# A change to a kernel

A Trainium2 kernel in Tile for eight cores. Each change is traced through the code before it is run; then its result is given, and at the end why.

## The inputs

From the reference program:

~~~python
D_MODEL = 1024
BATCH = 1
SEQ = 512
DEPTH = 2
GRID_W = 64
CTX_LEN = 256
N_MIXERS = 2
EXPAND = 2
E_HY = EXPAND * D_MODEL
FILTER_EMB = 33
FILTER_WIDTH = 64
DECAY_TARGET = 1e-2
FAST_DECAY_PCT = 0.3
SLOW_DECAY_PCT = 1.5
MAX_DECAY = math.log(DECAY_TARGET) / FAST_DECAY_PCT
MIN_DECAY = math.log(DECAY_TARGET) / SLOW_DECAY_PCT
HEAD_DIM = 128
N_HEADS = (EXPAND * D_MODEL) // HEAD_DIM
N_KV = N_HEADS // 4
GROUP = N_HEADS // N_KV
QD = N_HEADS * HEAD_DIM
KVD = N_KV * HEAD_DIM
ROPE_AXIS_DIM = HEAD_DIM // 2
ROPE_THETA = 10000.0
Q_BLOCK = 128
EPS = 1e-6
kernel_name = "hybrid_hyena_gqa_prefix_dit"
_drawn_inputs = setup_float32
def setup_float32(seed: int = 0) -> dict:
    key = jax.random.key(0)
    ks = jax.random.split(key, 32)
    f32 = jnp.float32
    na = (DEPTH + 1) // 2
    nb = DEPTH // 2
    def nrm(k, shape, scale):
        return jax.random.normal(k, shape, f32) * scale
    return {
        "x": nrm(ks[0], (BATCH, SEQ, D_MODEL), 1.0),
        "c": nrm(ks[1], (BATCH, D_MODEL), 1.0),
        "ctx": nrm(ks[2], (BATCH, CTX_LEN, D_MODEL), 1.0),
        "c_ctx": nrm(ks[3], (D_MODEL,), 1.0),
        "norm_g": 1.0 + nrm(ks[4], (DEPTH, D_MODEL), 0.05),
        "ada_w": nrm(ks[5], (DEPTH, D_MODEL, 3 * D_MODEL), D_MODEL ** -0.5),
        "ada_b": nrm(ks[6], (DEPTH, 3 * D_MODEL), 0.02),
        "hy_w_in": nrm(ks[7], (na, D_MODEL, 4 * E_HY), D_MODEL ** -0.5),
        "hy_conv_w": nrm(ks[8], (na, 3, 3 * E_HY), 3 ** -0.5),
        "hy_conv_b": nrm(ks[9], (na, 3 * E_HY), 0.02),
        "hy_fw1": nrm(ks[10], (na, FILTER_EMB, FILTER_WIDTH), FILTER_EMB ** -0.5),
        "hy_fb1": nrm(ks[11], (na, FILTER_WIDTH), 0.02),
        "hy_fw2": nrm(ks[12], (na, FILTER_WIDTH, FILTER_WIDTH), FILTER_WIDTH ** -0.5),
        "hy_fb2": nrm(ks[13], (na, FILTER_WIDTH), 0.02),
        "hy_fw3": nrm(ks[14], (na, FILTER_WIDTH, FILTER_WIDTH), FILTER_WIDTH ** -0.5),
        "hy_fb3": nrm(ks[15], (na, FILTER_WIDTH), 0.02),
        "hy_fw4": nrm(ks[16], (na, FILTER_WIDTH, 2 * E_HY), FILTER_WIDTH ** -0.5),
        "hy_freq": 1.0 + nrm(ks[17], (na, FILTER_WIDTH), 0.05),
        "hy_d": nrm(ks[18], (na, E_HY), 0.5),
        "hy_w_out": nrm(ks[19], (na, E_HY, D_MODEL), E_HY ** -0.5),
        "at_w_in": nrm(ks[20], (nb, D_MODEL, 2 * QD + 2 * KVD), D_MODEL ** -0.5),
        "at_q_g": 1.0 + nrm(ks[21], (nb, HEAD_DIM), 0.05),
        "at_k_g": 1.0 + nrm(ks[22], (nb, HEAD_DIM), 0.05),
        "at_w_out": nrm(ks[23], (nb, QD, D_MODEL), QD ** -0.5),
    }
def setup_float32(seed=0):
    import zlib
    import numpy as np
    out = dict(_drawn_inputs(seed))
    spreads = {}
    factors = {'ctx': 3.006,
     'hy_conv_b': 4.311,
     'hy_fb1': 8.0,
     'hy_fb2': 8.0,
     'hy_fb3': 8.0,
     'hy_freq': 8.0,
     'at_q_g': 8.0,
     'at_k_g': 8.0}
    for name, (base, spread) in spreads.items():
        noise = np.random.default_rng([zlib.crc32(name.encode()), seed]).standard_normal(out[name].shape)
        drawn = base * np.exp(spread * noise) if base else spread * noise
        out[name] = __import__('jax').numpy.asarray(drawn.astype(out[name].dtype))
    for name, factor in factors.items():
        out[name] = (out[name] * factor).astype(out[name].dtype)
    return out
def setup_inputs():
    return {k: jnp.asarray(v).astype(jnp.bfloat16) for k, v in setup_float32(0).items()}
~~~

## The kernel

This version passes the check below. Parts that the changes do not touch are left out, as marked.

~~~python
import math
import numpy as np
import ml_dtypes
import concourse.bass as bass
from concourse import mybir
F32 = mybir.dt.float32
BF16 = mybir.dt.bfloat16
FP16 = mybir.dt.float16
ALU = mybir.AluOpType
AF = mybir.ActivationFunctionType
AX = mybir.AxisListType
GROUPS = [list(range(8))]
EPS = 1e-6
LENS = {"l": 512, "c": 256}
OWN = {"l": 64, "c": 32}
MAGIC = 12582912.0
TWO_PI = 6.283185
def input_shard_spec():
    a8 = ("core_a", "core_b", "hbm")
    return {
        "x": (None, a8, None),
        "ctx": (None, a8, None),
        "c": (None, a8),
        "c_ctx": (a8,),
        "ada_w": (None, a8, None),
    }
def _time_order(L):
    return np.concatenate([np.arange(0, L, 2), np.arange(1, L, 2)])
def _freq_order(L):
    lo = np.arange(L // 2)
    return np.concatenate([lo, L - 1 - lo])
def _consts():
    f8 = np.float64
# ... lines 34 to 36 left out
    deltas = np.abs(np.linspace(lo_d, hi_d, 2048, dtype=np.float32)).astype(f8)
    for L in (512, 256):
        t = _time_order(L)
        w = np.pi * (np.arange(L) + 0.5) / L
        wl = w[: L // 2]
        for fn in (np.cos, np.sin):
            m = fn(np.outer(t, wl)).reshape(L // 128, 128, L // 2).transpose(1, 0, 2)
            filt.append(m.reshape(128, -1))
        wf = w[_freq_order(L)]
        mm = np.arange(L // 2) + 0.5
        for fn in (np.cos, np.sin):
            m = fn(np.outer(mm, wf))
            fwd.append(m.reshape(L // 256, 128, L).transpose(1, 0, 2).reshape(128, -1))
            inv.append(m.T.reshape(L // 128, 128, L // 2).transpose(1, 0, 2).reshape(128, -1))
        tl = np.linspace(0.0, 1.0, L, dtype=np.float32).astype(f8)
        dec.append(np.exp(-tl[t][:, None] * deltas[None]).reshape(L // 128, 128, 2048).transpose(1, 0, 2))
        ang = 2.0 * np.pi * np.arange(L) / L
        fr = np.linspace(1e-4, 15, 16, dtype=np.float32).astype(f8)
        z = np.concatenate([tl[:, None], np.cos(np.outer(ang, fr)), -np.sin(np.outer(ang, fr))], 1)
        zt.append(z[t].T)
    f16 = np.float16
    for i, L in ((0, 512), (2, 256)):
        hw = (L // 256) * (L // 2)
        filt.append(-filt[i][:, hw:])
        filt.append(-filt[i + 1][:, :hw])
    filt = np.concatenate(filt, 1).astype(f16)
    fwd = np.concatenate(fwd, 1).astype(f16)
# ... lines 64 to 69 stand in the diff
    ra, ca = np.outer(row, fi), np.outer(col, fi)
    cs = np.concatenate([np.cos(ra)] * 2 + [np.cos(ca)] * 2, 1)
    sn = np.concatenate([-np.sin(ra), np.sin(ra), -np.sin(ca), np.sin(ca)], 1)
    rope = np.stack([cs, sn], 0).reshape(2, 4, 128, 128).transpose(2, 0, 1, 3)
    ident = np.eye(128)
    return dict(filt=filt, fwd=fwd, inv=inv, dec=dec, z2=z2, ident=ident.astype(f16), rope=rope.reshape(128, -1).astype(f16))
def kernel(tc, ins, outs):
    nc = tc.nc
    K = _consts()
    dram = {k: nc.inline_tensor(np.ascontiguousarray(v), name="k_" + k) for k, v in K.items()}
    pid = nc.sync.partition_id()
    kvp = pid // 2
    SYNC = mybir.DependencyInfo(mybir.DependencyClass.Sync, mybir.DependencyReason.DATA)
    from contextlib import ExitStack
    with ExitStack() as st:
# ... lines 85 to 91 left out
        def S(shape, dt, name):
            return sb.tile(shape, dt, name=name)
        def T(shape, dt, name):
            return cur_pool[0].tile(shape, dt, name=name)
# ... lines 96 to 99 left out
        def W(shape, dt, tag, bufs=2):
            return cur_pool[0].tile(shape, dt, name=uniq(tag), tag=tag, bufs=bufs)
        def V16(tag, bufs=1):
            return W([128, 1024], FP16, tag, bufs)
        def V3(tag, a, b, bufs=1):
            return V16(tag, bufs)[:, 0:a * b].rearrange("p (a b) -> p a b", a=a)
        def PMM():
            return pp[0].tile([128, 512], F32, name=uniq("mm"), tag="mm", bufs=nmm[0])
        def PBIG():
            return pp[0].tile([128, 2, 512], F32, name=uniq("big"), tag="big", bufs=2)
        def PTP(dt=FP16):
            return pp[0].tile([128, 1024], dt, name=uniq("tp"), tag="tp", bufs=2)
        ET = mybir.EngineType
        st.enter_context(tc.manual_schedule(engines={ET.PE, ET.DVE, ET.Activation, ET.Pool, ET.SP}))
        def gather(every, mine, pattern, kw):
            with tc.collective(replica_groups=GROUPS, shared_outs=[every], sems=1) as cc:
                (recv,) = cc.sems
                inc = cc.remote_dma_broadcast_einops(every, mine, remote_sem=recv, **{kw: pattern})
                cc.wait_inc(recv, inc, acquire=[every])
        bq = []
        def bulk(out, in_, after=None):
            i = nc.sync.dma_start(out=out, in_=in_)
            if len(bq) >= 2:
                tc.add_manual_dep(i.ins, bq[-2].ins.name, SYNC, reason="pace loads")
            if after is not None:
                tc.add_manual_dep(i.ins, after.ins.name, SYNC, reason="pace loads")
            bq.append(i)
            return i
        warm = S([128, 4], F32, "warm")
        nc.vector.memset(warm[:], 0.0)
        xt = S([96, 1024], BF16, "xt")
# ... lines 131 to 150 stand in the diff
        for i, n in enumerate(["hy_freq", "hy_fb1", "hy_fb2", "hy_fb3"]):
# ... lines 152 to 170 stand in the diff
            nc.sync.dma_start(
                out=rowsB[NW + 6 * j:NW + 6 * j + 6, :],
                in_=ins["hy_conv_w"][0, j, :].rearrange("(s q) -> s q", s=3)[:, bass.ds(pid * 256, 256)].rearrange("s (h p) -> s h p", p=128))
        nc.sync.dma_start(
# ... lines 175 to 180 stand in the diff
        nc.vector.memset(mhalf[:], -0.5)
        h3 = T([128, 384], FP16, "h3")
        hz = T([128, 128], FP16, "hz")
# ... lines 184 to 191 stand in the diff
                nc.tensor.matmul(ps[:, 0:256], lhsT=zeros[:, 0:128], rhs=zeros[:], start=True, stop=True)
        def rsqrt(out, ss, n, p, w, name):
            v = S([128, w], F32, "v" + name)
            nc.vector.tensor_scalar(out=v[0:p, :], in0=ss, scalar1=1.0 / n, scalar2=EPS, op0=ALU.mult, op1=ALU.add)
            nc.gpsimd.tensor_tensor(out=out, in0=v[0:p, :], in1=mhalf[0:p, 0:w], op=ALU.pow)
        junk = S([128, 128], BF16, "junk")
# ... lines 198 to 227 stand in the diff
        def ada_mm(i):
            ps = PMM()
# ... lines 230 to 248 stand in the diff
        def sin_layer(ps, i, out):
            r = W([128, 384], F32, "sr", 1)
# ... lines 251 to 263 stand in the diff
                return sin_layer(ps[:, 0:384], i, None)
# ... lines 265 to 307 stand in the diff
        bulk(filt[:], dram["filt"][:, :])
        rope_ = S([128, 1024], FP16, "rope")
        bulk(rope_[:], dram["rope"][:, :])
        load_win(0)
        fwd = T([128, 2560], FP16, "fwd")
        bulk(fwd[:], dram["fwd"][:, :])
        inv = T([128, 2560], FP16, "inv")
        bulk(inv[:], dram["inv"][:, :])
        adaw.append(W([128, 3072], BF16, "adaw", 1))
        for q in range(2):
            bulk(adaw[1][:, 1536 * q:1536 * q + 1536], ins["ada_w"][1, :, 1536 * q:1536 * q + 1536])
        wout = [S([128, 16, 1024], BF16, "wout0"), None]
        def load_wout(i, name, after=None):
            v = ins[name][0, :, :].rearrange("(r h p) d -> p h r d", p=128, h=2)
            w = wout[i][:].rearrange("p (r h) d -> p h r d", h=2)
            for h in range(2):
                for q in range(4):
                    bulk(w[:, h, 2 * q:2 * q + 2, :], v[:, h, 2 * q:2 * q + 2, :], after)
        load_wout(0, "hy_w_out")
        wqkv = S([128, 8, 512], BF16, "wqkv")
        wz = S([128, 8, 256], BF16, "wz")
        aw = ins["at_w_in"][0, :, :].rearrange("(k p) n -> p k n", p=128)
        bulk(wqkv[:, :, 0:256], aw[:, :, bass.ds(pid * 256, 256)])
        bulk(wqkv[:, :, 256:384], aw[:, :, bass.ds(kvp * 128 + 2048, 128)])
        bulk(wqkv[:, :, 384:512], aw[:, :, bass.ds(kvp * 128 + 2560, 128)])
        bulk(wz[:], aw[:, :, bass.ds(pid * 256 + 3072, 256)])
# ... lines 334 to 340 stand in the diff
        SD = W([128, 3072], FP16, "sd", 1)[:].rearrange("p (t a b) -> p t a b", t=6, a=2)
        AM = W([128, 1536], FP16, "am", 1)[:].rearrange("p (t b) -> p t b", t=6)
        def filter_taps(tiles):
            for t in tiles:
                hf = t // 3
                a, b = 64 * hf, 64 * hf + 64
                c0 = 128 * (t % 3)
                edge = t in (0, 4)
                ps = PMM()
                nc.tensor.matmul(ps[:], lhsT=h3[a:b, c0:c0 + 128], rhs=w4s[a:b, :, :].rearrange("p a b -> p (a b)"), start=True, stop=not edge)
                if edge:
                    nc.tensor.matmul(ps[:], lhsT=hz[a:b, :], rhs=w4c[a:b, :, :].rearrange("p a b -> p (a b)"), start=False, stop=True)
                nc.vector.tensor_tensor(out=SD[:, t, :, :], in0=ps[:].rearrange("p (a b) -> p a b", a=2),
                                        in1=dect[:, t, :].unsqueeze(1).to_broadcast([128, 2, 256]), op=ALU.mult)
        def filter_abs(tiles):
            for t in tiles:
                ab = W([128, 2, 256], FP16, "ab")
# ... lines 358 to 362 left out
        def spectrum(s):
# ... lines 364 to 369 left out
            for fl in range(nl):
                for cs in range(2):
                    ps = PMM()
# ... lines 373 to 383 left out
                    nc.scalar.copy(Kx[:, fl, :, :].rearrange("p a b -> p (a b)"), ps[:])
            SPEC[s] = [Kr, Ki]
        def l1norm(s):
# ... lines 387 to 389 left out
            ps = PMM()
# ... lines 391 to 395 left out
            nc.vector.tensor_scalar(out=il[:], in0=ps[:, 0:2], scalar1=float(L), scalar2=None, op0=ALU.mult)
            nc.vector.reciprocal(il[:], il[:])
            SPEC[s].append(il)
        def proj(s, seg, h):
            L = LENS[s]
            ps = PMM()
            for k in range(8):
                nc.tensor.matmul(ps[:, 0:L], lhsT=win[seg][:, k, 128 * h:128 * h + 128], rhs=hsl(s, k), start=(k == 0), stop=(k == 7))
            return ps
        def half(tag, L, bufs):
            return W([128, 512], FP16, tag, bufs)[:, 0:L]
        def conv(s, seg, ps2):
            L = LENS[s]
            o = [half("cv", L, 4) for _ in range(2)]
            wc = [[colsB[:, NW + 6 * j + 2 * seg + h:NW + 6 * j + 2 * seg + h + 1] for j in range(3)] for h in range(2)]
            for h in range(2):
                b = colsB[:, NV + 2 * seg + h:NV + 2 * seg + h + 1]
                nc.scalar.activation(out=o[h], in_=ps2[h][:, 0:L], func=AF.Identity, bias=b, scale=wc[h][1])
            for h in range(2):
                nc.vector.scalar_tensor_tensor(out=o[h][:, 1:L], in0=ps2[h][:, 0:L - 1], scalar=wc[h][0], in1=o[h][:, 1:L], op0=ALU.mult, op1=ALU.add)
            for h in range(2):
                nc.vector.scalar_tensor_tensor(out=o[h][:, 0:L - 1], in0=ps2[h][:, 1:L], scalar=wc[h][2], in1=o[h][:, 0:L - 1], op0=ALU.mult, op1=ALU.add)
            return o
        HY = {}
        UD = {}
        def make_u(s, x1, vv):
# ... lines 422 to 425 left out
            for h in range(2):
                nc.vector.tensor_tensor(out=u[h][:], in0=x1[h], in1=vv[h], op=ALU.mult)
            for h in range(2):
                rev = u[h][:, 0:H][:, ::-1]
                nc.vector.tensor_tensor(out=eo[h][:, 0, :], in0=u[h][:, H:L], in1=rev, op=ALU.add)
                nc.vector.tensor_tensor(out=eo[h][:, 1, :], in0=u[h][:, H:L], in1=rev, op=ALU.subtract)
            HY[s] = [u, eo]
        def turn_u(s):
# ... lines 434 to 436 left out
            eoT_ = V16("eoT")
            eoT = eoT_[:, 0:nm * 512].rearrange("p (e m c) -> p e m c", e=2, m=nm)
            tp = PTP()
            for h in range(2):
                for e in range(2):
                    for m in range(nm):
                        j = ((e * nm + m) * 2 + h) * 128
                        nc.tensor.transpose(tp[:, j:j + 128], eo[h][:, e, 128 * m:128 * m + 128], id16)
            nc.scalar.copy(eoT_[:, 0:nm * 512], tp[:, 0:nm * 512])
            HY[s][1] = eoT
# ... lines 447 to 452 left out
        def conv_gate(s, seg, ps2):
            L = LENS[s]
            o = [half("cx", L, 2) for _ in range(2)]
            for h in range(2):
                wc = [colsB[:, NW + 6 * j + 2 * seg + h:NW + 6 * j + 2 * seg + h + 1] for j in range(3)]
                b = colsB[:, NV + 2 * seg + h:NV + 2 * seg + h + 1]
                nc.scalar.activation(out=o[h], in_=ps2[h][:, 0:L], func=AF.Identity, bias=b, scale=wc[1])
                if h == 1:
                    nc.vector.scalar_tensor_tensor(out=o[h][:, 1:L], in0=ps2[h][:, 0:L - 1], scalar=wc[0], in1=o[h][:, 1:L], op0=ALU.mult, op1=ALU.add)
                    nc.vector.scalar_tensor_tensor(out=o[h][:, 0:L - 1], in0=ps2[h][:, 1:L], scalar=wc[2], in1=o[h][:, 0:L - 1], op0=ALU.mult, op1=ALU.add)
# ... lines 463 to 467 left out
                nc.gpsimd.tensor_tensor(out=o[h][:, 1:L], in0=o[h][:, 1:L], in1=ta[:, 1:L], op=ALU.add)
                nc.gpsimd.tensor_tensor(out=o[h][:, 0:L - 1], in0=o[h][:, 0:L - 1], in1=tb[:, 0:L - 1], op=ALU.add)
            return o
        def gate(s, x0, sz):
            L = LENS[s]
            x0g = [half("x0g", L, 2) for h in range(2)]
            for h in range(2):
                nc.vector.tensor_tensor(out=x0g[h], in0=x0[h], in1=sz[h], op=ALU.mult)
            HY[s].append(x0g)
        def skip(s):
            L = LENS[s]
            ud = [half("cv", L, 4) for _ in range(2)]
            for h in range(2):
                nc.vector.tensor_scalar(out=ud[h], in0=HY[s][0][h][:], scalar1=colsB[:, ND + h:ND + h + 1], scalar2=None, op0=ALU.mult)
            UD[s] = ud
        def fft_fwd(s):
            L = LENS[s]
            nf, nm = L // 128, L // 256
            eoT = HY[s][1]
            Kr, Ki = SPEC[s][:2]
            fo = FOFF[s]
            Y = T([128, nf, 2, 256], BF16, "Y" + s)
            for f in range(nf):
                ps = PMM()
                for e in range(2):
                    for m in range(nm):
                        c0 = fo + e * nm * L + m * L + f * 128
                        nc.tensor.matmul(ps[:, 256 * e:256 * e + 256], lhsT=fwd[:, c0:c0 + 128], rhs=eoT[:, e, m, :], start=(m == 0), stop=(m == nm - 1))
                U = W([128, 2, 256], BF16, "U")
                nc.scalar.copy(U[:].rearrange("p a b -> p (a b)"), ps[:])
                m1 = W([128, 2, 256], BF16, "m1")
                m2 = W([128, 2, 256], BF16, "m2")
                nc.vector.tensor_tensor(out=m1[:], in0=U[:], in1=Kr[:, f % (nf // 2), f // (nf // 2), :].unsqueeze(1).to_broadcast([128, 2, 256]), op=ALU.mult)
                nc.vector.tensor_tensor(out=m2[:], in0=U[:, ::-1, :], in1=Ki[:, f % (nf // 2), f // (nf // 2), :].unsqueeze(1).to_broadcast([128, 2, 256]), op=ALU.mult)
                nc.vector.tensor_tensor(out=Y[:, f, 0, :], in0=m1[:, 0, :], in1=m2[:, 0, :], op=ALU.subtract)
                nc.vector.tensor_tensor(out=Y[:, f, 1, :], in0=m1[:, 1, :], in1=m2[:, 1, :], op=ALU.add)
            HY[s].append(Y)
        def fft_out(s):
            L = LENS[s]
            HY[s].append([S([128, L], FP16, "g_%d%s" % (h, s)) for h in range(2)])
        def fft_inv(s, h):
# ... lines 509 to 511 left out
            _, _, Y, x0g, g = HY[s]
# ... lines 513 to 515 left out
            ps = PMM()
# ... lines 517 to 520 left out
            ys = W([128, 512], FP16, "ys")
            nc.scalar.activation(out=ys[:, 0:L], in_=ps[:, 0:L], func=AF.Identity, scale=il[:, h:h + 1])
            yy = W([128, 512], FP16, "yy")
            nc.vector.tensor_tensor(out=yy[:, H:L], in0=ys[:, 0:H], in1=ys[:, H:L], op=ALU.add)
            nc.vector.tensor_tensor(out=yy[:, 0:H][:, ::-1], in0=ys[:, 0:H], in1=ys[:, H:L], op=ALU.subtract)
            nc.vector.tensor_tensor(out=yy[:, 0:L], in0=yy[:, 0:L], in1=ud[h], op=ALU.add)
            nc.vector.tensor_tensor(out=g[h][:], in0=yy[:, 0:L], in1=x0g[h], op=ALU.mult)
            return g
        def a2a_half(g, s, name):
            ev = S([128, 8, OWN[s]], FP16, name)
            gather(ev[:], g, "R p (S t) -> S p R t", "rearrange")
            return ev
        def out_half(ps, gA, w, s, h, ks=(0, 8)):
            n = OWN[s]
# ... lines 535 to 540 left out
        def residual(ps, md, s, base, out):
            n = OWN[s]
            v_ = VEC[s]
            y = res_tile(n)
            for q in range(2):
                nc.vector.tensor_tensor(out=y[:, 4 * q:4 * q + 4, :], in0=ps[q][:, 0:4 * n].rearrange("p (k t) -> p k t", k=4), in1=md[:, 16 + 4 * q:20 + 4 * q, v_:v_ + 1].to_broadcast([128, 4, n]), op=ALU.mult)
            for q in range(2):
                nc.vector.tensor_tensor(out=out[:, 4 * q:4 * q + 4, :], in0=y[:, 4 * q:4 * q + 4, :], in1=base[:, 4 * q:4 * q + 4, :], op=ALU.add)
        X1 = {}
        def layer1_x(s, ps):
            n = OWN[s]
            o, e = HO[s]
            x1 = S([128, 8, n], FP16, "x1" + s)
            residual(ps, md0, s, xT[:, :, o:e], x1[:])
# ... lines 555 to 558 left out
        def layer1_rms(s):
            n = OWN[s]
            v_ = VEC[s]
            x1, sq = X1[s]
            p2 = PMM()
# ... lines 564 to 568 left out
            nc.vector.tensor_tensor(out=xg, in0=x1[:], in1=gsc1[:, :, v_:v_ + 1].to_broadcast([128, 8, n]), op=ALU.mult)
            return r, xg
        def layer1_norm(s, r, xg):
            n = OWN[s]
            v_ = VEC[s]
            dg = S([64, 64], FP16, "dg" + s)
            nc.vector.tensor_scalar(out=dg[0:n, 0:n], in0=id16[0:n, 0:n], scalar1=r[0:n, :], scalar2=None, op0=ALU.mult)
            p3 = PMM()
            nc.tensor.matmul(p3[:, 0:n], lhsT=ones16[0:n, :], rhs=dg[0:n, 0:n], start=True, stop=True)
            ho = [S([128, 4, n], FP16, "ho%d%s" % (q, s)) for q in range(2)]
            for q in range(2):
                nc.vector.tensor_tensor(out=ho[q][:], in0=xg[:, 4 * q:4 * q + 4, :], in1=p3[:, 0:n].unsqueeze(1).to_broadcast([128, 4, n]), op=ALU.mult)
                nc.vector.tensor_tensor(out=ho[q][:], in0=ho[q][:], in1=sh1[:, 4 * q:4 * q + 4, v_:v_ + 1].to_broadcast([128, 4, n]), op=ALU.add)
            ev = [S([128, 4, 8 * n], FP16, "h1%d%s" % (q, s)) for q in range(2)]
            with tc.collective(replica_groups=GROUPS, shared_outs=[ev[0][:], ev[1][:]], sems=2) as cc:
                inc = [cc.remote_dma_broadcast_einops(ev[q][:], ho[q][:], remote_sem=cc.sems[q], repeat="R p k t -> S p k (R t)") for q in range(2)]
                for q in range(2):
                    cc.wait_inc(cc.sems[q], inc[q], acquire=[ev[q][:]])
# ... lines 587 to 600 stand in the diff
        sc_ = 128.0 ** -0.5
        nc.scalar.activation(out=gains[:, 0, 0, :], in_=gq[:, 0, :], func=AF.Copy, scale=sc_)
        nc.scalar.copy(gains[:, 0, 1, :], gq[:, 1, :])
        for hv in range(2):
            nc.scalar.copy(gains[:, 1, :, :].rearrange("p g (a b c) -> p g a b c", a=2, b=2)[:, :, :, hv, :],
                           gains[:, 0, :, :].rearrange("p g (a b c) -> p g a b c", a=2, b=2)[:, :, :, 1 - hv, :])
        filter_taps(range(2))
        b2 = proj2("l", 2)
        vv_ = conv("l", 2, b2)
        filter_taps(range(2, 4))
        make_u("l", x1_, vv_)
        filter_abs(range(2))
        modulate("c")
# ... lines 614 to 618 left out
        for a in range(2):
            for hh in range(3):
                gi = 0 if hh < 2 else 1
                nc.gpsimd.tensor_tensor(out=tabs[:, a, :, hh, :], in0=rope[:, a, :, :],
                                        in1=gains[:, a, gi, :].unsqueeze(1).to_broadcast([128, 4, 128]), op=ALU.mult)
        turn_u("l")
        spectrum("l")
        fft_fwd("l")
        ada_mm(1)
        gather(evs[1][:], part[1][:], "R p f -> S p R f", "repeat")
        x0_ = conv_gate("l", 0, b0)
        b3 = proj2("l", 3)
        sz = gate_z("l", b3)
        skip("l")
        gate("l", x0_, sz)
# ... lines 634 to 640 stand in the diff
        fft_inv("l", 0)
        gl = fft_inv("l", 1)
        gAl = [S([128, 8, 64], FP16, "gA%dl" % h) for h in range(2)]
        with tc.collective(replica_groups=GROUPS, shared_outs=[gAl[0][:], gAl[1][:]], sems=2) as cc:
            inc = [cc.remote_dma_broadcast_einops(gAl[h][:], gl[h][:], remote_sem=cc.sems[h], rearrange="R p (S t) -> S p R t") for h in range(2)]
            for h in range(2):
                cc.wait_inc(cc.sems[h], inc[h], acquire=[gAl[h][:]])
        bc1 = proj2("c", 1)
        cx1 = conv("c", 1, bc1)
        bc2 = proj2("c", 2)
        cvv = conv("c", 2, bc2)
        make_u("c", cx1, cvv)
        ps = [PMM(), PMM()]
        for _ in range(8):
            nc.tensor.matmul(ps[0][:, 0:256], lhsT=zeros[:, 0:128], rhs=zeros[:], start=True, stop=True)
# ... lines 656 to 672 left out
        with tc.collective(replica_groups=GROUPS, shared_outs=[gAc[0][:], gAc[1][:]], sems=2) as cc:
            inc = [cc.remote_dma_broadcast_einops(gAc[h][:], gc[h][:], remote_sem=cc.sems[h], rearrange="R p (S t) -> S p R t") for h in range(2)]
            for h in range(2):
                cc.wait_inc(cc.sems[h], inc[h], acquire=[gAc[h][:]])
# ... lines 677 to 689 left out
        def head_rsqrt(t, a, b):
            nc.vector.tensor_scalar(out=vsq[:, t, a:b], in0=ssq[:, t, a:b], scalar1=1.0 / 128, scalar2=EPS, op0=ALU.mult, op1=ALU.add)
            nc.gpsimd.tensor_tensor(out=rq[:, t, a:b], in0=vsq[:, t, a:b], in1=mhalf[:, a:b], op=ALU.pow)
        def qkv_mm(tt):
            ps = PMM() if tt % 2 == 0 else PBIG()[:, 0, :]
# ... lines 695 to 698 left out
            p16 = W([128, 3, 128], FP16, "p16")
            nc.scalar.copy(p16[:].rearrange("p a b -> p (a b)"), ps[:, 0:384])
            nc.scalar.copy(V[:, tt, :], ps[:, 384:512])
            return p16
        def qkv_rope(tt, p16):
            head_rsqrt(tt, 0, 3)
            t1 = W([128, 3, 128], FP16, "t1")
            t2 = W([128, 3, 128], FP16, "t2")
            nc.vector.tensor_tensor(out=t1[:], in0=p16[:], in1=tabs[:, 0, tt, :, :], op=ALU.mult)
            v5 = lambda ap: ap.rearrange("p h (a b c) -> p (h a) b c", a=2, b=2)
            for half in range(2):
                nc.vector.tensor_tensor(out=v5(t2[:])[:, :, half, :], in0=v5(p16[:])[:, :, 1 - half, :], in1=v5(tabs[:, 1, tt, :, :])[:, :, half, :], op=ALU.mult)
            nc.vector.tensor_tensor(out=t1[:], in0=t1[:], in1=t2[:], op=ALU.add)
            kk = W([128, 128], FP16, "kk")
            nc.vector.tensor_scalar(out=kk[:], in0=t1[:, 2, :], scalar1=rq[:, tt, 2:3], scalar2=None, op0=ALU.mult)
            return t1, kk
        def qkv_turn(tt, t1, kk):
            tp = PTP()
            for hh in range(2):
                nc.tensor.transpose(tp[:, 128 * hh:128 * hh + 128], t1[:, hh, :], id16)
            nc.tensor.transpose(tp[:, 256:384], kk[:], id16)
            nc.scalar.copy(qT[:, :, 128 * tt:128 * tt + 128], tp[:, 0:256].rearrange("p (a b) -> p a b", a=2))
            nc.vector.tensor_copy(out=kT[:, 128 * tt:128 * tt + 128], in_=tp[:, 256:384])
        gz = T([128, 2, 512], FP16, "gz")
        def z_gate(h):
            ps = PMM()
            for k in range(8):
                nc.tensor.matmul(ps[:], lhsT=wz[:, k, 128 * h:128 * h + 128], rhs=h1l[k // 4][:, k % 4, :], start=(k == 0), stop=(k == 7))
            th = W([128, 512], FP16, "th")
            nc.scalar.activation(out=th[:], in_=ps[:], func=AF.Tanh, scale=0.5)
            nc.vector.scalar_tensor_tensor(out=gz[:, h, :], in0=th[:], scalar=1.0, in1=ps[:], op0=ALU.add, op1=ALU.mult)
        def ctx_mm(cc):
            ps = PMM()
            for k in range(8):
                nc.tensor.matmul(ps[:, 0:256], lhsT=h1c[k // 4][:, k % 4, 128 * cc:128 * cc + 128], rhs=wqkv[:, k, 256:512], start=(k == 0), stop=(k == 7))
            nc.scalar.activation(out=junk[:, 0:128], in_=ps[:, 0:128], func=AF.Square, accum_out=ssq[:, 4 + cc, 2:3])
            return ps
        def ctx_turn(ps2):
            v2 = lambda t: t[:, 4:6, 2]
            nc.vector.tensor_scalar(out=v2(vsq), in0=v2(ssq), scalar1=1.0 / 128, scalar2=EPS, op0=ALU.mult, op1=ALU.add)
            nc.gpsimd.tensor_tensor(out=v2(rq), in0=v2(vsq), in1=mhalf[:, 0:2], op=ALU.pow)
            for cc in range(2):
                nc.scalar.copy(V[:, 4 + cc, :], ps2[cc][:, 128:256])
            nc.scalar.activation(out=warm[:, 0:2], in_=warm[:, 2:4], func=AF.Exp)
            kc = [W([128, 128], FP16, "kc") for _ in range(2)]
            tp = PTP()
            for cc in range(2):
                nc.vector.scalar_tensor_tensor(out=kc[cc][:], in0=ps2[cc][:, 0:128], scalar=rq[:, 4 + cc, 2:3], in1=gains[:, 0, 1, :], op0=ALU.mult, op1=ALU.mult)
                nc.tensor.transpose(tp[:, 128 * cc:128 * cc + 128], kc[cc][:], id16)
            nc.scalar.copy(kT[:, 512:768], tp[:, 0:256])
# ... lines 749 to 754 left out
        ps = [PBIG()[:, 0, :], PMM()]
# ... lines 756 to 768 left out
        pc = [ctx_mm(cc) for cc in range(2)]
# ... lines 770 to 773 left out
        AT = {}
        def at_scores(i):
# ... lines 776 to 781 left out
            nm_ = W([128, 2], F32, "nm")
            nc.vector.tensor_reduce(out=nm_[:, 0:1], in_=s_, axis=AX.X, op=ALU.max, negate=True)
            AT[i] = (s_, nm_)
        def at_recip(i):
            P, sm = AT[i]
            rs = W([128, 1], F32, "rs_")
            nc.vector.reciprocal(rs[:], sm[:])
            AT[i] = (P, rs)
        def at_exp(i):
            h, tt = tiles[i]
            s_, nm_ = AT[i]
            nc.vector.tensor_tensor(out=nm_[:, 1:2], in0=nm_[:, 0:1], in1=rq[:, tt, h:h + 1], op=ALU.mult)
            P = W([128, 768], FP16, "P", 3)
            sm = W([128, 1], F32, "sm_", 3)
            nc.scalar.activation(out=P[:], in_=s_, func=AF.Exp, bias=nm_[:, 1:2], scale=rq[:, tt, h:h + 1], accum_out=sm[:])
            AT[i] = (P, sm)
        def at_norm(i):
            P, rs = AT[i]
            nc.vector.tensor_scalar(out=P[:], in0=P[:], scalar1=rs[:], scalar2=0.5, op0=ALU.mult, op1=ALU.mult)
        def at_turn(i):
            P, _ = AT[i]
            tp = PTP()
            for j in range(6):
                nc.tensor.transpose(tp[:, 128 * j:128 * j + 128], P[:, 128 * j:128 * j + 128], id16)
            PT = W([128, 768], FP16, "PT")
            nc.scalar.copy(PT[:], tp[:, 0:768])
            AT[i] = PT
        def at_values(i):
            h, tt = tiles[i]
            PT = AT[i]
            po = PMM() if i < 5 else PBIG()[:, 0, :]
            for j in range(6):
                nc.tensor.matmul(po[:, 0:128], lhsT=V[:, j, :], rhs=PT[:, 128 * j:128 * j + 128], start=(j == 0), stop=(j == 5))
            nc.vector.tensor_tensor(out=og[h][:, 128 * tt:128 * tt + 128], in0=po[:, 0:128], in1=gz[:, h, 128 * tt:128 * tt + 128], op=ALU.mult)
        oA = []
        yps = None
        for i in range(11):
# ... lines 819 to 830 left out
            if i == 6:
                oA.append(a2a_half(og[0][:], "l", "oA0"))
            if i >= 8:
                if i == 8:
                    yps = [PMM(), PMM()]
# ... lines 836 to 842 left out
        for q in range(2):
            tp = PTP(BF16)
# ... lines 845 to 847 left out
        with tc.collective(replica_groups=GROUPS, shared_outs=[foA[0][:], foA[1][:]], sems=2) as cc:
            inc = [cc.remote_dma_broadcast_einops(foA[q][:], fo[q][:], remote_sem=cc.sems[q], repeat="R p f -> S p R f") for q in range(2)]
            for q in range(2):
                cc.wait_inc(cc.sems[q], inc[q], acquire=[foA[q][:]])
        for q in range(2):
            nc.sync.dma_start(out=ov[q], in_=foA[q][:])
~~~

## The check

Each version is built for the chip and then run in the instruction-level simulator with its race detector on. The run must end, and the outputs must be finite and agree with the reference within bounds. A version can fail by a data race, a semaphore race, a deadlock, NaN or inf, wrong values, a read of memory that it has not written, or a refusal by the build. The simulator fills memory that was never written with NaN and refuses most reads of bytes that still belong to an earlier tile. Tile gives a tile its slot at its first write; tiles of one tag take their slots in the order in which the code first writes them, while other ready work may be reordered; a deadlock over slots is found when the kernel is built.

## Change 1, to the kernel above

~~~diff
--- before.py
+++ after.py
@@ -64,6 +64,7 @@
     inv = np.concatenate(inv, 1).astype(f16)
     dec = np.concatenate(dec, 1).astype(ml_dtypes.bfloat16)
     z2 = np.concatenate(zt, 1).astype(np.float32).reshape(33, 2, 384).transpose(1, 0, 2).reshape(66, 384)
+    z2 = np.concatenate([z2, np.repeat(np.eye(2, dtype=np.float32), 33, 0)], 1)
     row = np.repeat(np.arange(8), 64)
     col = np.tile(np.arange(64), 8)
     fi = 1.0 / (10000.0 ** (np.arange(0, 64, 2) / 64.0))
@@ -131,20 +132,25 @@
         crow = T([2, 128], BF16, "crow")
         id16_ = S([128, 128], FP16, "id16")
         id16 = id16_[:]
-        z2 = W([128, 512], F32, "eoT", 1)[0:66, 0:384]
-        bd1b = T([66, 128], BF16, "bd1b")
+        z2 = W([128, 512], F32, "eoT", 1)[0:66, 0:386]
+        fw1 = T([66, 64], BF16, "fw1")
         bd1 = T([66, 128], F32, "bd1")
         bd23 = T([128, 2, 128], F32, "bd23")
         fw23 = T([128, 2, 64], BF16, "fw23")
         rowsF = T([4, 128], BF16, "rowsF")
         rowsA = T([64, 128], BF16, "rowsA")
-        nc.vector.memset(bd1b[:], 0.0)
-        nc.vector.memset(bd23[:], 0.0)
         adaw = [W([128, 3072], BF16, "adaw", 1)]
         NG, NB = 0, 16
+        win = {}
+        def load_win(seg, after=None):
+            t = T([128, 8, 256], BF16, "win%d" % seg)
+            bulk(t[:], ins["hy_w_in"][0, :, bass.ds(pid * 256 + seg * 2048, 256)].rearrange("(k p) n -> p k n", p=128), after)
+            win[seg] = t
         nc.sync.dma_start(out=xt[0:64, :], in_=ins["x"][0, :, :])
+        nc.scalar.dma_start(out=xt[64:96, :], in_=ins["ctx"][0, :, :])
+        nc.sync.dma_start(out=adaw[0][:], in_=ins["ada_w"][0, :, :])
         nc.scalar.dma_start(out=id16, in_=dram["ident"][:, :])
-        nc.sync.dma_start(out=xt[64:96, :], in_=ins["ctx"][0, :, :])
+        nc.sync.dma_start(out=z2, in_=dram["z2"][:, :])
         nc.scalar.activation(out=warm[:, 0:2], in_=warm[:, 2:4], func=AF.Silu)
         nc.scalar.dma_start(out=crow[0:1, :], in_=ins["c"][:, :])
         nc.scalar.dma_start(out=crow[1:2, :], in_=ins["c_ctx"][:].unsqueeze(0))
@@ -152,19 +158,10 @@
             nc.gpsimd.dma_start(out=rowsF[i:i + 1, :].rearrange("o (a b) -> o a b", a=2), in_=ins[n][0:1, :].unsqueeze(1).to_broadcast([1, 2, 64]))
         for j, n in enumerate(["hy_fw2", "hy_fw3"]):
             nc.gpsimd.dma_start(out=fw23[:, j, :], in_=ins[n][0:1, :, :].to_broadcast([2, 64, 64]))
-        for q in range(2):
-            nc.sync.dma_start(out=adaw[0][:, 1536 * q:1536 * q + 1536], in_=ins["ada_w"][0, :, 1536 * q:1536 * q + 1536])
-        nc.sync.dma_start(out=z2, in_=dram["z2"][:, :])
+        load_win(1)
+        w4 = T([128, 2, 256], BF16, "w4")
         for hf in range(2):
-            nc.sync.dma_start(out=bd1b[33 * hf:33 * hf + 33, 64 * hf:64 * hf + 64], in_=ins["hy_fw1"][0, :, :])
-        win = {}
-        def load_win(seg, after=None):
-            t = T([128, 8, 256], BF16, "win%d" % seg)
-            bulk(t[:], ins["hy_w_in"][0, :, bass.ds(pid * 256 + seg * 2048, 256)].rearrange("(k p) n -> p k n", p=128), after)
-            win[seg] = t
-        w4 = T([128, 2, 256], BF16, "w4")
-        nc.sync.dma_start(out=w4[0:64, :, :], in_=ins["hy_fw4"][0, :, :].rearrange("p (j q) -> p j q", j=2)[:, :, bass.ds(pid * 256, 256)])
-        nc.sync.dma_start(out=w4[64:128, :, :], in_=ins["hy_fw4"][0, :, :].rearrange("p (j q) -> p j q", j=2)[:, :, bass.ds(pid * 256, 256)])
+            nc.sync.dma_start(out=w4[64 * hf:64 * hf + 64, :, :], in_=ins["hy_fw4"][0, :, :].rearrange("p (j q) -> p j q", j=2)[:, :, bass.ds(pid * 256, 256)])
         rowsB = T([26, 128], BF16, "rowsB")
         NW, NV, ND = 0, 18, 24
         for j in range(3):
@@ -175,6 +172,9 @@
             out=rowsB[NV:NV + 6, :],
             in_=ins["hy_conv_b"][0, :].rearrange("(s q) -> s q", s=3)[:, bass.ds(pid * 256, 256)].rearrange("s (h p) -> s h p", p=128))
         nc.sync.dma_start(out=rowsB[ND:ND + 2, :], in_=ins["hy_d"][0, bass.ds(pid * 256, 256)].rearrange("(h p) -> h p", p=128))
+        zeros = S([128, 256], FP16, "zeros")
+        nc.vector.memset(zeros[:], 0.0)
+        nc.vector.memset(bd23[:], 0.0)
         ones16 = S([128, 128], FP16, "ones16")
         nc.vector.memset(ones16[:], 1.0)
         mhalf = S([128, 4], F32, "mhalf")
@@ -184,8 +184,6 @@
         nc.vector.memset(hz[:], 0.0)
         idb = S([128, 128], BF16, "idb")
         nc.vector.tensor_copy(out=idb[:], in_=id16)
-        zeros = S([128, 256], FP16, "zeros")
-        nc.gpsimd.memset(zeros[:], 0.0)
         def keep_warm(n):
             ps = PMM()
             for _ in range(n):
@@ -198,30 +196,36 @@
         junk0 = W([128, 1536], FP16, "am", 1)[:, 0:1024]
         ss0 = S([96, 1], F32, "ss0")
         nc.scalar.activation(out=junk0[0:96, :], in_=xt[:], func=AF.Square, accum_out=ss0[:])
+        nc.scalar.dma_start(out=fw1[:], in_=ins["hy_fw1"][0:1, :, :].to_broadcast([2, 33, 64]))
         nc.scalar.dma_start(out=rowsA[0:16, :], in_=ins["norm_g"][:, :].rearrange("i (k p) -> (i k) p", p=128))
         nc.scalar.dma_start(out=rowsA[16:64, :], in_=ins["ada_b"][:, :].rearrange("i (k p) -> (i k) p", p=128))
         r0 = S([96, 1], F32, "r0")
         rsqrt(r0[:], ss0[:], 1024, 96, 1, "n0")
-        xn = W([128, 3072], FP16, "sd", 1)[0:96, 0:1024]
-        nc.vector.tensor_scalar(out=xn, in0=xt[:], scalar1=r0[:], scalar2=None, op0=ALU.mult)
+        dg0 = T([96, 96], FP16, "dg0")
+        nc.vector.tensor_scalar(out=dg0[:], in0=id16[0:96, 0:96], scalar1=r0[:], scalar2=None, op0=ALU.mult)
         sc = S([128, 2], FP16, "sc")
         tp = PTP(BF16)
         nc.tensor.transpose(tp[:, 0:2], crow[:], idb[0:2, 0:2])
         nc.scalar.activation(out=sc[:], in_=tp[:, 0:2], func=AF.Silu)
-        tp = PTP()
-        for k in range(8):
-            nc.tensor.transpose(tp[:, 96 * k:96 * k + 96], xn[:, 128 * k:128 * k + 128], id16[0:96, 0:96])
         own = {}
         HO = {"l": (0, 64), "c": (64, 96)}
-        xna = {s: T([128, 8, 8 * OWN[s]], FP16, "xna" + s) for s in "lc"}
-        for s in "lc":
-            a, e = HO[s]
-            own[s] = W([128, 512], FP16, "cv", 4)[:, 0:8 * OWN[s]]
-            nc.vector.tensor_copy(out=own[s].rearrange("p (k t) -> p k t", k=8), in_=tp[:, 0:768].rearrange("p (k t) -> p k t", k=8)[:, :, a:e])
-        nc.vector.tensor_copy(out=bd1[:], in_=bd1b[:])
+        pso = [PMM() for _ in range(3)]
+        for k in range(8):
+            nc.tensor.matmul(pso[k // 4][:, 64 * (k % 4):64 * (k % 4) + 64], lhsT=xt[0:64, 128 * k:128 * k + 128], rhs=dg0[0:64, 0:64], start=True, stop=True)
+        for k in range(8):
+            nc.tensor.matmul(pso[2][:, 32 * k:32 * k + 32], lhsT=xt[64:96, 128 * k:128 * k + 128], rhs=dg0[64:96, 64:96], start=True, stop=True)
+        xl = [T([128, 8, 256], FP16, "xnal%d" % q) for q in range(2)]
+        xc = T([128, 8, 256], FP16, "xnac")
+        ol = W([128, 512], FP16, "cv", 4)
+        own["l"] = [ol[:, 256 * q:256 * q + 256] for q in range(2)]
+        own["c"] = W([128, 512], FP16, "cv", 4)[:, 0:256]
+        nc.vector.tensor_copy(out=own["l"][0], in_=pso[0][:, 0:256])
+        nc.scalar.copy(own["l"][1], pso[1][:, 0:256])
+        nc.vector.tensor_copy(out=own["c"], in_=pso[2][:, 0:256])
         def hsl(s, k):
-            n = OWN[s]
-            return xna[s][:, :, k * n:k * n + n]
+            if s == "l":
+                return xl[k // 4][:, :, (k % 4) * 64:(k % 4) * 64 + 64]
+            return xc[:, :, k * 32:k * 32 + 32]
         colsA = S([128, 64], F32, "colsA")
         part = [S([128, 48], F32, "adap%d" % i) for i in range(2)]
         evs = [S([128, 8, 48], F32, "adae%d" % i) for i in range(2)]
@@ -230,19 +234,41 @@
             for m in range(24):
                 nc.tensor.matmul(ps[:, 2 * m:2 * m + 2], lhsT=adaw[i][:, 128 * m:128 * m + 128], rhs=sc[:], start=True, stop=True)
             return nc.scalar.copy(part[i][:], ps[:, 0:48])
+        gb = [S([128, 8], F32, "adagb%d" % i) for i in range(2)]
+        def ada_pre(i):
+            nc.vector.scalar_tensor_tensor(out=gb[i][:], in0=colsA[:, NB + 24 * i + 8:NB + 24 * i + 16], scalar=1.0, in1=colsA[:, NG + 8 * i:NG + 8 * i + 8], op0=ALU.add, op1=ALU.mult)
         def ada_fin(i):
-            ev = evs[i]
+            ev = evs[i][:].rearrange("p r f -> p f r")
             md = S([128, 24, 2], F32, "adam%d" % i)
-            red = nc.vector.tensor_reduce(out=md[:].rearrange("p m v -> p (m v)"), in_=ev[:].rearrange("p r f -> p f r"), axis=AX.X, op=ALU.add)
-            nc.vector.tensor_tensor(out=md[:], in0=md[:], in1=colsA[:, NB + 24 * i:NB + 24 * i + 24].unsqueeze(2).to_broadcast([128, 24, 2]), op=ALU.add)
+            mf = md[:].rearrange("p m v -> p (m v)")
             g = S([128, 8, 2], F32, "adag%d" % i)
-            nc.vector.tensor_scalar(out=g[:], in0=md[:, 8:16, :], scalar1=1.0, scalar2=None, op0=ALU.add)
-            nc.vector.tensor_tensor(out=g[:], in0=g[:], in1=colsA[:, NG + 8 * i:NG + 8 * i + 8].unsqueeze(2).to_broadcast([128, 8, 2]), op=ALU.mult)
-            return g, md, red
-        tp = PTP(BF16)
-        nc.tensor.transpose(tp[:, 0:4], rowsF[:], idb[0:4, 0:4])
+            nc.vector.tensor_reduce(out=mf[:, 0:32], in_=ev[:, 0:32, :], axis=AX.X, op=ALU.add)
+            nc.vector.tensor_tensor(out=g[:], in0=md[:, 8:16, :], in1=colsA[:, NG + 8 * i:NG + 8 * i + 8].unsqueeze(2).to_broadcast([128, 8, 2]), op=ALU.mult)
+            nc.vector.tensor_tensor(out=md[:, 0:8, :], in0=md[:, 0:8, :], in1=colsA[:, NB + 24 * i:NB + 24 * i + 8].unsqueeze(2).to_broadcast([128, 8, 2]), op=ALU.add)
+            nc.vector.tensor_tensor(out=g[:], in0=g[:], in1=gb[i][:].unsqueeze(2).to_broadcast([128, 8, 2]), op=ALU.add)
+            return g, md
+        def ada_gate(i, md):
+            ev = evs[i][:].rearrange("p r f -> p f r")
+            mf = md[:].rearrange("p m v -> p (m v)")
+            nc.vector.tensor_reduce(out=mf[:, 32:48], in_=ev[:, 32:48, :], axis=AX.X, op=ALU.add)
+            nc.vector.tensor_tensor(out=md[:, 16:24, :], in0=md[:, 16:24, :], in1=colsA[:, NB + 24 * i + 16:NB + 24 * i + 24].unsqueeze(2).to_broadcast([128, 8, 2]), op=ALU.add)
+        part0 = ada_mm(0)
+        with tc.collective(replica_groups=GROUPS, shared_outs=[evs[0][:], xl[0][:], xl[1][:], xc[:]], sems=4) as cc:
+            ag = [(evs[0][:], part[0][:]), (xl[0][:], own["l"][0]), (xl[1][:], own["l"][1]), (xc[:], own["c"])]
+            incs = [cc.remote_dma_broadcast_einops(o, i, remote_sem=s, repeat="R p f -> S p R f") for (o, i), s in zip(ag, cc.sems)]
+            for (o, i), s, inc in zip(ag, cc.sems, incs):
+                cc.wait_inc(s, inc, acquire=[o])
+        def xt_turn():
+            tp = PTP(BF16)
+            for k in range(8):
+                nc.tensor.transpose(tp[:, 96 * k:96 * k + 96], xt[:, 128 * k:128 * k + 128], idb[0:96, 0:96])
+            return tp
+        tpF = PTP(BF16)
+        nc.tensor.transpose(tpF[:, 0:4], rowsF[:], idb[0:4, 0:4])
         colsF = T([128, 4], F32, "colsF")
-        nc.vector.tensor_copy(out=colsF[:], in_=tp[:, 0:4])
+        nc.vector.tensor_copy(out=colsF[:], in_=tpF[:, 0:4])
+        for hf in range(2):
+            nc.vector.tensor_scalar(out=bd1[:, 64 * hf:64 * hf + 64], in0=fw1[:], scalar1=z2[:, 384 + hf:385 + hf], scalar2=None, op0=ALU.mult)
         frq = T([128, 4], F32, "frq")
         nc.vector.tensor_scalar(out=frq[:, 0:1], in0=colsF[:, 0:1], scalar1=1.0 / (2.0 * math.pi), scalar2=None, op0=ALU.mult)
         nc.vector.tensor_tensor(out=frq[:, 1:4], in0=frq[:, 0:1].to_broadcast([128, 3]), in1=colsF[:, 1:4], op=ALU.mult)
@@ -251,13 +277,12 @@
             m = W([128, 384], F32, "sm", 1)
             nc.vector.tensor_scalar(out=r[:], in0=ps, scalar1=frq[:, 0:1], scalar2=frq[:, i + 1:i + 2], op0=ALU.mult, op1=ALU.add)
             nc.vector.tensor_scalar(out=m[:], in0=r[:], scalar1=MAGIC, scalar2=MAGIC, op0=ALU.add, op1=ALU.subtract)
-            last_sub[0] = nc.vector.tensor_tensor(out=r[:], in0=r[:], in1=m[:], op=ALU.subtract)
+            nc.vector.tensor_tensor(out=r[:], in0=r[:], in1=m[:], op=ALU.subtract)
             nc.scalar.activation(out=m[:] if out is None else out, in_=r[:], func=AF.Sin, scale=TWO_PI)
             return m
-        last_sub = [None]
         def mlp_mm(i, cur):
             ps = PMM()
-            nc.tensor.matmul(ps[:, 0:384], lhsT=bd1[:] if i == 0 else bd23[:, i - 1, :], rhs=z2 if i == 0 else cur[:], start=True, stop=True)
+            nc.tensor.matmul(ps[:, 0:384], lhsT=bd1[:] if i == 0 else bd23[:, i - 1, :], rhs=z2[:, 0:384] if i == 0 else cur[:], start=True, stop=True)
             return ps
         def mlp_act(i, ps):
             if i < 2:
@@ -265,43 +290,30 @@
             sin_layer(ps[:, 0:384], i, h3[:])
             nc.vector.tensor_copy(out=hz[0:64, 0:1], in_=h3[0:64, 0:1])
             nc.vector.tensor_copy(out=hz[64:128, 0:1], in_=h3[64:128, 128:129])
+        ps_l0 = mlp_mm(0, None)
+        tp = PTP(BF16)
+        nc.tensor.transpose(tp[:, 0:64], rowsA[:], idb[0:64, 0:64])
+        tpx = xt_turn()
+        cur = mlp_act(0, ps_l0)
         for hf in range(2):
             nc.vector.tensor_copy(out=bd23[64 * hf:64 * hf + 64, :, 64 * hf:64 * hf + 64], in_=fw23[64 * hf:64 * hf + 64, :, :])
-        cur = mlp_act(0, mlp_mm(0, None))
-        part0 = ada_mm(0)
-        load_win(1, part0)
-        with tc.collective(replica_groups=GROUPS, shared_outs=[xna["l"][:], evs[0][:], xna["c"][:]], sems=3) as cc:
-            s0, s1, s2 = cc.sems
-            i0 = cc.remote_dma_broadcast_einops(xna["l"][:], own["l"], remote_sem=s0, repeat="R p f -> S p R f")
-            i1 = cc.remote_dma_broadcast_einops(evs[0][:], part[0][:], remote_sem=s1, repeat="R p f -> S p R f")
-            i2 = cc.remote_dma_broadcast_einops(xna["c"][:], own["c"], remote_sem=s2, repeat="R p f -> S p R f")
-            cc.wait_inc(s0, i0, acquire=[xna["l"][:]])
-            cc.wait_inc(s1, i1, acquire=[evs[0][:]])
-            cc.wait_inc(s2, i2, acquire=[xna["c"][:]])
+        nc.vector.tensor_copy(out=colsA[:], in_=tp[:, 0:64])
+        ada_pre(0)
+        xT = S([128, 8, 96], BF16, "xT")
+        nc.scalar.copy(xT[:].rearrange("p k t -> p (k t)"), tpx[:, 0:768])
+        load_win(2, part0)
         w4s = T([128, 2, 256], FP16, "w4s")
         w4c = T([128, 2, 256], FP16, "w4c")
         nc.gpsimd.tensor_tensor(out=w4s[:, 0, :], in0=w4[:, 0, :], in1=w4[:, 1, :], op=ALU.add)
         nc.gpsimd.tensor_tensor(out=w4s[:, 1, :], in0=w4[:, 0, :], in1=w4[:, 1, :], op=ALU.subtract)
-        tp = PTP(BF16)
-        nc.tensor.transpose(tp[:, 0:64], rowsA[:], idb[0:64, 0:64])
-        nc.vector.tensor_copy(out=colsA[:], in_=tp[:, 0:64])
-        load_win(2, part0)
         gq = S([128, 2, 128], BF16, "gq")
         nc.sync.dma_start(out=gq[:, 0, :], in_=ins["at_q_g"][0, :].partition_broadcast(128))
         nc.sync.dma_start(out=gq[:, 1, :], in_=ins["at_k_g"][0, :].partition_broadcast(128))
-        tp = PTP(BF16)
-        nc.tensor.transpose(tp[:, 0:26], rowsB[:], idb[0:26, 0:26])
-        colsB = T([128, 26], F32, "colsB")
-        nc.vector.tensor_copy(out=colsB[:], in_=tp[:, 0:26])
-        tp = PTP(BF16)
-        for k in range(8):
-            nc.tensor.transpose(tp[:, 96 * k:96 * k + 96], xt[:, 128 * k:128 * k + 128], idb[0:96, 0:96])
-        xT = S([128, 8, 96], BF16, "xT")
-        nc.scalar.copy(xT[:].rearrange("p k t -> p (k t)"), tp[:, 0:768])
+        keep_warm(8)
         ps_l1 = mlp_mm(1, cur)
-        gsc0, md0, red0 = ada_fin(0)
+        gsc0, md0 = ada_fin(0)
         VEC = {"l": 0, "c": 1}
-        load_win(3, red0)
+        load_win(3)
         dect = T([128, 6, 256], BF16, "dect")
         bulk(dect[:], dram["dec"][:, :, bass.ds(pid * 256, 256)])
         filt = T([128, 3840], FP16, "filt")
@@ -334,7 +346,7 @@
         def modulate(s):
             v_ = VEC[s]
             for k in range(8):
-                if s == "l" and k not in (2, 4, 6):
+                if s == "l" and k not in (2, 6):
                     nc.vector.tensor_scalar(out=hsl(s, k), in0=hsl(s, k), scalar1=gsc0[:, k, v_:v_ + 1], scalar2=md0[:, k, v_:v_ + 1], op0=ALU.mult, op1=ALU.add)
                 else:
                     nc.scalar.activation(out=hsl(s, k), in_=hsl(s, k), func=AF.Identity, scale=gsc0[:, k, v_:v_ + 1], bias=md0[:, k, v_:v_ + 1])
@@ -587,14 +599,21 @@
             return ev
         def proj2(s, seg):
             return [proj(s, seg, h) for h in range(2)]
-        keep_warm(8)
         modulate("l")
-        b1 = [proj("l", 1, 0)]
+        b1 = [PMM(), PMM()]
+        for kh in range(2):
+            for h in range(2):
+                for k in range(4 * kh, 4 * kh + 4):
+                    nc.tensor.matmul(b1[h][:], lhsT=win[1][:, k, 128 * h:128 * h + 128], rhs=hsl("l", k), start=(k == 0), stop=(k == 7))
         cur = mlp_act(1, ps_l1)
+        ada_gate(0, md0)
+        tp = PTP(BF16)
+        nc.tensor.transpose(tp[:, 0:26], rowsB[:], idb[0:26, 0:26])
+        colsB = T([128, 26], F32, "colsB")
+        nc.vector.tensor_copy(out=colsB[:], in_=tp[:, 0:26])
         ps_l2 = mlp_mm(2, cur)
         nc.scalar.activation(out=w4c[:, 0, :], in_=w4[:, 1, :], func=AF.Copy, scale=-1.0)
         nc.scalar.copy(w4c[:, 1, :], w4[:, 1, :])
-        b1.append(proj("l", 1, 1))
         mlp_act(2, ps_l2)
         x1_ = conv("l", 1, b1)
         gains = S([128, 2, 2, 128], FP16, "gains")
@@ -634,7 +653,9 @@
         l1norm("l")
         spectrum("c")
         filter_abs(range(4, 6))
-        gsc1, md1, _ = ada_fin(1)
+        ada_pre(1)
+        gsc1, md1 = ada_fin(1)
+        ada_gate(1, md1)
         sh1 = S([128, 8, 2], FP16, "sh1")
         nc.vector.tensor_copy(out=sh1[:], in_=md1[:, 0:8, :])
         fft_out("l")
~~~

### Trace

1. Hunks in order.
- `_consts`: `z2` gains `np.repeat(np.eye(2), 33, 0)`, so it becomes 66x386.
- Loads: `z2` view 0:386 (tag "eoT"); `bd1b` replaced by `fw1` [66,64]; `load_win` defined earlier; ctx moves to the scalar queue; `adaw[0]` in one DMA; `load_win(1)` unconditional.
- Memsets: `zeros` moves from Pool to DVE; `bd23` memset moves later.
- Norm: `xn` (tag "sd") and its eight transposes replaced by `dg0` and 16 matmuls into three PMM tiles; `xna` becomes `xl[0]`, `xl[1]`, `xc`; `own` re-cut (tag "cv").
- Ada: `gb`, `ada_pre`, `ada_gate`; `ada_fin` split.
- Collective moved up, sems 3 to 4.
- `bd1` built on DVE; `last_sub` and `red0` removed; transposes of rowsA, xt, rowsB moved; `keep_warm(8)` earlier.
- `modulate`: k=4 goes to DVE. `b1` interleaved over h. `ada_pre(1)`, `ada_gate(1, md1)` added.

2. Is `bd1` fully written without a memset? For hf=0 the line `out=bd1[:, 64 * hf:64 * hf + 64], in0=fw1[:], scalar1=z2[:, 384 + hf:385 + hf]` writes columns 0:64 on all 66 rows; column 384 holds 1 for rows 0..32 and 0 for 33..65. hf=1 does columns 64:128 with the reverse. The result is the block diagonal of two `hy_fw1`. `fw1` rows come from `to_broadcast([2, 33, 64])`, so row 33+r repeats row r, all 66 written. The destination is [66,64] against [2,33,64]: 4224 elements in the same order on both sides. A DMA source may repeat; the Trainium skill forbids only a destination naming an element twice. The scalar is fp32 [66,1], legal for VectorE. `mlp_mm(0)` takes `z2[:, 0:384]`, so the new columns stay out of the product. Closed.

3. Does the "eoT" slot still fit? [128,512] F32 is 2048 bytes, and V16 is 1024 fp16, also 2048. 386 < 512. The later `eoT_` must wait for `bd1` and `mlp_mm(0)`, both far ahead of `turn_u`. Closed.

4. Norm matmuls. `dg0` = ident x r0 on 96 rows, zeros elsewhere because r0 is finite (EPS added, `xt` written by two DMAs covering 0:64 and 64:96). For k=0: lhsT `xt[0:64, 0:128]`, rhs `dg0[0:64, 0:64]`, output `pso[0][:, 0:64]` [128,64] = xt[t,f]·r0[t]. k=5: `pso[1][:, 64:128]`. k=7: `pso[1][:, 192:256]`. Context k=7: K=32 at partitions 64:96 for both operands, output columns 224:256 of `pso[2]`. Start partition 64 is a legal row position. The operands are bf16 against fp16, as with bf16 `win` against fp16 `hsl`; both are 16-bit.

Does start=True in a shared bank destroy neighbours? It clears bits, not data, and no product here accumulates, so columns 0:64 survive. Do different row tiles meet in one bank? Rows 0..63 write `pso[0]` and `pso[1]`, rows 64..95 write `pso[2]`; live tiles own separate banks. Rounding r0 to fp16 costs about 2^-11 relative, the same size as the fp16 rounding already applied to `xn`. Closed on values and collisions.

5. Gather layout. `own["l"][q]` is 256 columns, (k%4)*64+t. `xl[q]` [128,8,256] receives "R p f -> S p R f". `hsl("l", 5)` reads `xl[1][:, :, 64:128]`, giving [128,8,64] with token 64R+t. `hsl("c", 7)` reads `xc[:, :, 224:256]`. The halves of `ol` come from DVE (`pso[0]`) and ACT (`pso[1]`), disjoint bytes and banks. Two "cv" tiles are taken, as before. Closed.

6. Collective. Could one semaphore meet two increments? There are four pairs and four `cc.sems`; zip binds `evs[0]`, `xl[0]`, `xl[1]`, `xc` each to its own sem, and each wait uses its own `inc` with its own acquire. Can it wait on something queued behind it? Its sources are `part[0]` (ACT copy after `ada_mm(0)`) and `own`, all written earlier. Pool work feeding them is the r0 power, also earlier. `w4s` on Pool now comes after the collective, as it did. No cycle.

7. `ada_fin`. `mf[:, 0:32]` covers m 0..15. g = m·norm + gb, gb = (bias+1)·norm, equal to (m+bias+1)·norm. Shift 0:8 receives its bias columns NB+24i..+8. `ada_gate` fills 16:24 from f 32:48 with bias NB+24i+16..+24. md 8:16 lacks bias now, but `modulate` takes `gsc0` for scale and md0 0:8 for bias, and `residual` takes 16:24. Is colsA ready for `ada_pre(0)`? Yes: `nc.vector.tensor_copy(out=colsA[:], in_=tp[:, 0:64])` stands right before it. `ada_gate(0, md0)` precedes any `residual("l")`, and `ada_gate(1, md1)` follows `ada_fin(1)` at once. Closed.

8. Slots of "tp", bufs=2. First writes in order: crow, tpF, rowsA, tpx, rowsB. rowsA needs crow's slot, freed by the Silu into `sc`. tpx needs tpF's, freed by `colsF`, which on DVE waits only for tpF. rowsB needs rowsA's, freed by the `colsA` copy, which precedes `ada_fin`. tpx is read by the ACT copy to xT after `sin_layer(0)`, whose inputs are `ps_l0` and `frq`. No queue waits on a later instruction of its own chain.

9. Slots of "mm"; the value of nmm is in left-out lines. First writes: pso x3, ada, ps_l0, keep_warm, ps_l1, b1[0], b1[1], ps_l2. Every pso copy waits only on its matmuls. With three slots: keep_warm A, ps_l1 B, b1[0] C, b1[1] A, then ps_l2 needs B, freed by DVE in `mlp_act(1)`, which precedes conv. With only two slots ps_l2 would wait for b1, read by conv behind `mlp_act(2)`: a cycle. Is nmm at least three? b1 is two PMM tiles that conv reads on ACT and DVE after `mlp_act(2)` in the old order too, where b1[1] could reuse ps_l2 only after its DVE read, so that part does not settle it. The printed attention loop holds `yps = [PMM(), PMM()]` while `PMM() if i < 5 else PBIG()` avoids a third, so that loop does not prove it either. The value cannot be read; early PSUM need is only "mm" and "tp" (two banks), which leaves six banks unless PBIG shares the pool, when two remain. That is an open, modest risk.

10. `b1` order: h0 k0..3, h1 k0..3, h0 k4..7, h1 k4..7. Start falls on k=0 and stop on k=7 in separate banks, so the interleaved groups do not clear each other. `colsB` is written before `conv("l", 1, b1)`. rowsB is filled by SP DMAs issued before. Closed.

11. SP order: `load_win(2, part0)` waits on an ACT copy that needs `adaw[0]`, crow and id16, none loaded after it. `load_win(3)` paces on win1. `adaw[1]` waits for `ada_mm(0)`'s reads. `bd23` memset precedes its block copies on DVE, and `zeros` precedes `keep_warm`. `last_sub`, `red0` and `xna` have no printed reader left. SBUF: xna 8192+4096 bytes equals xl 2x4096 plus xc 4096; `fw1` and `dg0` against `bd1b` change little.

12. The riskiest new access is the context product from partitions 64:96 beside the 0:64 products. It is closed by `pso = [PMM() for _ in range(3)]` giving it a bank of its own. The remaining doubt is the unseen nmm in step 9, where two slots would deadlock the build. No certain fault was found, so a pass is forecast.

Verdict before the run: it passes the check (chance of passing: 84 in 100).

### Result

The version passed the check.

## Why change 1 passed

A near version was refused by the build:

~~~text
AssertionError: TensorCopy input 0 (fw1_113) accesses 33 partitions starting at partition 33; an SBUF/PSUM operand of a non-DMA instruction must start at partition 0 (up to 128 partitions), 64 (up to 64) or 32 or 96 (up to 32)
~~~

From that version to this one:

~~~diff
--- before.py
+++ after.py
@@ -65,4 +65,5 @@
     dec = np.concatenate(dec, 1).astype(ml_dtypes.bfloat16)
     z2 = np.concatenate(zt, 1).astype(np.float32).reshape(33, 2, 384).transpose(1, 0, 2).reshape(66, 384)
+    z2 = np.concatenate([z2, np.repeat(np.eye(2, dtype=np.float32), 33, 0)], 1)
     row = np.repeat(np.arange(8), 64)
     col = np.tile(np.arange(64), 8)
@@ -132,5 +133,5 @@
         id16_ = S([128, 128], FP16, "id16")
         id16 = id16_[:]
-        z2 = W([128, 512], F32, "eoT", 1)[0:66, 0:384]
+        z2 = W([128, 512], F32, "eoT", 1)[0:66, 0:386]
         fw1 = T([66, 64], BF16, "fw1")
         bd1 = T([66, 128], F32, "bd1")
@@ -175,5 +176,4 @@
         nc.vector.memset(zeros[:], 0.0)
         nc.vector.memset(bd23[:], 0.0)
-        nc.vector.memset(bd1[:], 0.0)
         ones16 = S([128, 128], FP16, "ones16")
         nc.vector.memset(ones16[:], 1.0)
@@ -269,5 +269,5 @@
         nc.vector.tensor_copy(out=colsF[:], in_=tpF[:, 0:4])
         for hf in range(2):
-            nc.vector.tensor_copy(out=bd1[33 * hf:33 * hf + 33, 64 * hf:64 * hf + 64], in_=fw1[33 * hf:33 * hf + 33, :])
+            nc.vector.tensor_scalar(out=bd1[:, 64 * hf:64 * hf + 64], in0=fw1[:], scalar1=z2[:, 384 + hf:385 + hf], scalar2=None, op0=ALU.mult)
         frq = T([128, 4], F32, "frq")
         nc.vector.tensor_scalar(out=frq[:, 0:1], in0=colsF[:, 0:1], scalar1=1.0 / (2.0 * math.pi), scalar2=None, op0=ALU.mult)
@@ -283,5 +283,5 @@
         def mlp_mm(i, cur):
             ps = PMM()
-            nc.tensor.matmul(ps[:, 0:384], lhsT=bd1[:] if i == 0 else bd23[:, i - 1, :], rhs=z2 if i == 0 else cur[:], start=True, stop=True)
+            nc.tensor.matmul(ps[:, 0:384], lhsT=bd1[:] if i == 0 else bd23[:, i - 1, :], rhs=z2[:, 0:384] if i == 0 else cur[:], start=True, stop=True)
             return ps
         def mlp_act(i, ps):
~~~

The place most likely to break was the construction of `bd1`. Its two diagonal blocks hold 33 rows each, so the second starts at partition 33.

The near version copied block by block: `out=bd1[33 * hf:33 * hf + 33, ...]` from `fw1[33 * hf:33 * hf + 33, :]`. For hf=1 the build refused it: `accesses 33 partitions starting at partition 33`. The deciding rule comes from that message: a non-DMA operand in SBUF or PSUM starts at partition 0, 64, 32 or 96, with at most 32 partitions at 32 or 96.

The version that passed never slices partitions there. `in0=fw1[:], scalar1=z2[:, 384 + hf:385 + hf]` starts at partition 0 over all 66 rows, and the 0/1 columns that `np.repeat(np.eye(2, dtype=np.float32), 33, 0)` adds zero the wrong half. Both halves of the columns are written in full, so the dropped memset of `bd1` is not missed. `rhs=z2[:, 0:384]` keeps the mask columns out of the matmul.

The other partition-offset operands that this change adds, `xt[64:96, ...]` and `dg0[64:96, 64:96]`, start at 64 with 32 rows, which the message allows.

On a chip. No chip run of this version is shown, and a pass in the simulator leaves that open.

The trace in hindsight. The forecast was right. Step 2 decided it for values: it found all 66 rows and 128 columns of `bd1` written and the mask columns kept out. It did not say that a 33-row slice at partition 33 is illegal, which is why the mask exists; step 4 checked a start partition only for the context matmul.

Step 6's remark on `w4s` holds, since those Pool instructions follow the collective both before and after the change. No count in the steps checked comes out otherwise: 66·64 = 4224, and xna's 8192+4096 bytes equal 2x4096 plus 4096.

Step 9 rested on the left-out nmm; the pass settles that its value does not deadlock this order in the build.

To carry over. When a compute instruction replaces DMAs that placed blocks at odd partitions, check each operand's start partition and count against the rule in the message; a per-partition 0/1 mask over all rows from partition 0 avoids the slice.
